# A change to a kernel

A Trainium2 kernel in raw Bass. Each change is traced through the code before it is run; then its result is given, and at the end why.

## The inputs

From the reference program:

~~~python
D_MODEL = 1024
BATCH = 1
SEQ = 512
DEPTH = 2
HEAD_DIM = 64
N_HEADS_SB = 4
N_HEADS_FOX = 4
DIL_PATTERNS = ((128, 1), (512, 4), (2048, 16))
N_HEADS_PER_DIL = 4
N_HEADS_DIL = N_HEADS_PER_DIL * len(DIL_PATTERNS)
N_HEADS_MEM = 4
N_MEM = 256
N_BRANCH = 4
Q_BLOCK = 128
ROPE_THETA = 10000.0
EPS = 1e-6
NEG_BIG = -1e4
W_SB = N_HEADS_SB * HEAD_DIM
W_FOX = N_HEADS_FOX * HEAD_DIM
W_DILQKV = N_HEADS_DIL * HEAD_DIM
W_DIL = N_HEADS_PER_DIL * HEAD_DIM
W_MEM = N_HEADS_MEM * HEAD_DIM
IN_SPLITS = (W_SB,) * 4 + (W_FOX,) * 4 + (N_HEADS_FOX,) + (W_DILQKV,) * 3 + (W_DIL, W_MEM, W_MEM, N_BRANCH * D_MODEL)
D_IN = 4 * W_SB + 4 * W_FOX + N_HEADS_FOX + 3 * W_DILQKV + W_DIL + 2 * W_MEM + N_BRANCH * D_MODEL
kernel_name = 'hybrid_sb_fox_dilated_mem_gated'
F32 = jnp.float32
_drawn_inputs = setup_inputs
def setup_inputs(seed: int = 0) -> dict:
    key = jax.random.key(seed)
    ks = jax.random.split(key, 13)
    def nrm(k, shape, fan_in):
        return jax.random.normal(k, shape, F32) * fan_in ** -0.5
    return {
        'x': jax.random.normal(ks[0], (BATCH, SEQ, D_MODEL), F32),
        'mem': jax.random.normal(ks[1], (BATCH, N_MEM, D_MODEL), F32),
        'ln_gain': 1.0 + 0.02 * jax.random.normal(ks[2], (DEPTH, D_MODEL), F32),
        'mem_ln_gain': 1.0 + 0.02 * jax.random.normal(ks[3], (DEPTH, D_MODEL), F32),
        'qk_gain': 1.0 + 0.02 * jax.random.normal(ks[4], (DEPTH, 6, HEAD_DIM), F32),
        'w_in': nrm(ks[5], (DEPTH, D_MODEL, D_IN), D_MODEL),
        'b_forget': jax.random.uniform(ks[6], (DEPTH, N_HEADS_FOX), F32, 2.0, 6.0),
        'w_mem_kv': nrm(ks[7], (DEPTH, D_MODEL, 2 * W_MEM), D_MODEL),
        'w_br_sb': nrm(ks[8], (DEPTH, W_SB, D_MODEL), W_SB),
        'w_br_fox': nrm(ks[9], (DEPTH, W_FOX, D_MODEL), W_FOX),
        'w_br_dil': nrm(ks[10], (DEPTH, W_DIL, D_MODEL), W_DIL),
        'w_br_mem': nrm(ks[11], (DEPTH, W_MEM, D_MODEL), W_MEM),
        'w_out': nrm(ks[12], (DEPTH, D_MODEL, D_MODEL), D_MODEL),
    }
def setup_inputs(seed=0):
    import zlib
    import numpy as np
    out = dict(_drawn_inputs(seed))
    spreads = {}
    factors = {'ln_gain': 5.208, 'mem_ln_gain': 8.0, 'qk_gain': 8.0}
    for name, (base, spread) in spreads.items():
        noise = np.random.default_rng([zlib.crc32(name.encode()), seed]).standard_normal(out[name].shape)
        drawn = base * np.exp(spread * noise) if base else spread * noise
        out[name] = __import__('jax').numpy.asarray(drawn.astype(out[name].dtype))
    for name, factor in factors.items():
        out[name] = (out[name] * factor).astype(out[name].dtype)
    return out
~~~

## The kernel

This version passes the check below. Parts that the changes do not touch are left out, as marked.

~~~python
from contextlib import ExitStack
import concourse.bass as bass
import numpy as np
from concourse import mybir
P = 128
D = 1024
S = 512
MEM = 256
DEPTH = 2
KT = D // P
HALF = KT // 2
TT = S // P
HD = 64
NH = 4
NG = 3
STRIDE = 4
ROPE_THETA = 10000.0
EPS = 1e-6
NEG = -1e30
EXP_CAP = 1e19
F_LOW = 32
BY_CLASS = 64
RAW_SLOTS = 4
SPLIT_SLOTS = 4
EARLY = SPLIT_SLOTS - 1
P_SLOTS = 3
ROOM_AT_END = 4
ROOM = 5
CONST_LOADS = 4 + 2 * DEPTH
F32 = mybir.dt.float32
F32R = mybir.dt.float32r
ALU = mybir.AluOpType
ACT = mybir.ActivationFunctionType
AX = mybir.AxisListType
DIL, SB, MM, FOX = "dil", "sb", "mem", "fox"
BRANCHES = (DIL, SB, MM, FOX)
W = NH * HD
COLS = {
# ... lines 39 to 44 left out
D_IN = GATE0 + 4 * D
GATE_ORDER = {SB: 0, FOX: 1, DIL: 2, MM: 3}
GAIN = {(FOX, "q"): 0, (FOX, "k"): 1, (DIL, "q"): 2, (DIL, "k"): 3, (MM, "q"): 4, (MM, "k"): 5}
OUT_BANK = (0, 1, 2, 0)
DIL_CHUNKS = 4
BLOCKS = {MM: (((0, 0, 2), (1, 2 * P, 2)), ((2, 0, 2), (3, 2 * P, 2))),
          FOX: (((3, 0, 4),), ((2, 0, 3), (0, 3 * P, 1)), ((1, 0, 2),))}
class Tile:
    def __init__(self, kind, branch, idx):
        self.kind, self.branch, self.idx = kind, branch, idx
        self.items = []
        self.n = 0
        self.width = MEM if kind in ("mk", "mv") else S
    @property
    def normed(self):
        return self.kind == "mk" or (self.kind in "qk" and self.branch != SB)
    @property
    def rope(self):
        return self.kind in "qk" and self.branch == DIL
    @property
    def raw(self):
        return self.kind not in ("g", "y", "o")
    @property
    def of_h(self):
        return self.kind not in ("mk", "mv", "y", "o")
def plan_layer():
    steps, tiles, stream = [], [], []
    def add(kind, *args):
        steps.append((kind, *args))
    def source(t):
        if t.kind in ("mk", "mv"):
            return [("kv", h, (t.idx + 2 * (t.kind == "mv")) * P) for h in range(2)]
        if t.kind == "g":
            return [("in", h, GATE0 + GATE_ORDER[t.branch] * D + t.idx * P) for h in range(2)]
        if t.kind == "y":
            return [(t.branch, 0, t.idx * P)]
        if t.kind == "o":
            return [("out", h, t.idx * P) for h in range(2)]
        return [("in", h, COLS[t.branch][t.kind] + t.idx * P) for h in range(2)]
    def source_tiles(item):
        return 2 if stream[item][0] in BRANCHES else HALF
    def new(kind, branch=None, idx=0):
        t = Tile(kind, branch, idx)
        t.n = len(tiles)
        for s in source(t):
            t.items.append(len(stream))
            stream.append(s)
        tiles.append(t)
        return t
    def row_scores(p):
        return [[("row", DIL, 2 * p + e, c + i) for i in range(2) for e in range(2)] for c in range(0, DIL_CHUNKS, 2)]
    def room():
        return [("room",)]
    def stick_breaking():
        order = [(p, j) for p in range(2) for j in reversed(range(TT))]
        def both(kind, s):
            return [(kind, *order[s], e) for e in range(2)]
# ... lines 102 to 148 left out
        def both(kind, s):
            return [(kind, *order[s], e) for e in range(2)]
# ... lines 151 to 165 left out
    def dense(group, others=(), lag=1):
        others = list(others)
        weight = sum(map(len, others))
        places = sum(source_tiles(n) for t in group for n in t.items)
        done = given = 0
        order = [(t, h, i) for t in group for h, item in enumerate(t.items) for i in range(source_tiles(item))]
        for t, h, i in order:
            item = t.items[h]
            if i == 0:
                add("split", item + SPLIT_SLOTS - 1)
            add("mm", t, h, i)
            done += 1
            while given * places < weight * done:
                unit = others.pop(0)
                steps.extend(unit)
                given += len(unit)
            if i < source_tiles(item) - 1:
                continue
            if h == 0:
                if waiting[2] and waiting[2][-1].normed:
                    add("low", waiting[2][-1])
                for r in waiting[5]:
                    add("post5", r)
                waiting[5] = []
                while waiting[2] and len(waiting[2]) >= max(lag, 1 + waiting[2][0].normed) and not (waiting[3] and waiting[3][-1].rope and waiting[2][0].rope):
                    waiting[3].append(waiting[2].pop(0))
                    add("post2", waiting[3][-1])
            if h == len(t.items) - 1:
                add("post1", t)
                for r in waiting[3]:
                    add("post3", r)
                for r in waiting[4]:
                    add("post4", r)
                waiting[5] = waiting[4]
                waiting[4] = [r for r in waiting[3] if r.rope]
                waiting[3] = []
                waiting[2].append(t)
    def pair_of(kind, b):
        return [new(kind, b, i) for i in range(2)]
    def named(*names):
        return [new(kind, MM if kind[0] == "m" else DIL, i) for kind, i in names]
    dense(named(("q", 0), ("k", 0), ("q", 2), ("k", 2), ("q", 4), ("k", 4), ("q", 1), ("k", 1)),
          [room(), [("x_sum",)]] + [room()] * 4 + [[("mem_square",)]] + [room()] * 2 + [[("mem_rest",)]] + [room()] * 2 + [[("mem_sum",)]] + [room()], lag=2)
    dense(named(("v", 0), ("q", 3), ("k", 3), ("v", 2), ("q", 5), ("k", 5), ("v", 4)),
          [room()] * 2 + [unit for c in range(4) for unit in
                          ([("mem_high", c)] + ([("mem_low", c - 1)] if c else []), room())] + [[("mem_low", 3)], room()], lag=2)
    dense(named(("v", 1), ("mk", 0), ("v", 3), ("mk", 1), ("v", 5), ("z", 0), ("mv", 0), ("z", 1), ("mv", 1)),
          [room()] * 2 + row_scores(0) + [room()] * 6 + row_scores(1) + [room()] * 3 + [[("max", DIL)]] + [room()] * 4, lag=2)
    dense([new(kind, SB, i) for i in range(2) for kind in "qkv"] + [new("f", FOX)] + pair_of("z", SB)
# ... lines 215 to 228 left out
    def __init__(self, sem, keys):
        self.sem = sem
        self.n = {k: i + 1 for i, k in enumerate(keys)}
        assert len(self.n) == len(keys)
    def of(self, key, ago=0):
        return self.sem, self.n[key] + (Signal.now - ago) * len(self.n)
    def before(self, key):
        n = self.of(key)[1] - 1
        return (self.sem, n) if n else None
class Ring:
    def __init__(self, n, users):
        self.n, self.users = n, users
        self.at = {u[0]: i for i, u in enumerate(users)}
    def slot(self, user):
        return (self.at[user] + Signal.now * len(self.users)) % self.n
    def before(self, user):
        i = self.at[user] - self.n
        if i >= 0:
            return self.users[i][1].of(self.users[i][2])
        return self.users[i][1].of(self.users[i][2], ago=1) if Signal.now else None
def constants():
    i = np.arange(P)
    k, q = i[:, None], i[None, :]
    pack = [
        k == q,
        np.ones((P, P)),
        k // HD == q // HD,
        k >= q,
        k < q,
        NEG * (k > q), NEG * (k >= q), NEG * (k < q), NEG * ((q > k) | ((q - k) % STRIDE != 0)),
        NEG * ((k > q) | ((q - k) % STRIDE != 0)),
    ]
    square = np.stack([np.broadcast_to(a, (P, P)).astype(np.float32) for a in pack], 1)
    pick = np.eye(NH, dtype=np.float32)
    inv = np.float32(ROPE_THETA) ** (-np.arange(HD // 2, dtype=np.float32) / np.float32(HD // 2))
    ang = inv.astype(np.float32)[:, None] * np.arange(S, dtype=np.float32)[None]
    cos, sin = np.cos(ang), np.sin(ang)
    rope = np.stack([np.concatenate([cos, cos] * 2), np.concatenate([-sin, sin] * 2)], 1)
    return dict(square=square, pick=pick, rope=rope.astype(np.float32))
IDENT, ONES, HEADSUM, LATER, EARLIER, M_CAUSAL, M_STRICT, M_BAND, M_COMB_T, M_COMB = range(10)
def build(nc, x_in, mem_in_dram, ln_gain, mem_ln_gain, qk_gain, w_in, b_forget, w_mem_kv, w_br, w_out,
          c_square, c_pick, c_rope, out):
    steps, tiles, stream = plan_layer()
    n_items = len(stream)
    all_items = DEPTH * n_items
    of_kind = lambda kind: [s[1:] for s in steps if s[0] == kind]
    x_dram = nc.dram_tensor("x_scratch", (P, KT * S), F32, kind="Internal").ap()
    ctx = ExitStack()
    with ctx:
        def sb(name, shape, dt=F32):
            return ctx.enter_context(nc.sbuf_tensor(name, shape, dt))
        def bank(name):
            return ctx.enter_context(nc.psum_tensor(name, [P, 512], F32))
        def sem(name):
            return ctx.enter_context(nc.semaphore(name))
        h_hi = sb("h_hi", [P, KT, S], F32R)
        h_lo = sb("h_lo", [P, KT, S], F32R)
        w_raw = sb("w_raw", [P, RAW_SLOTS, HALF * P])
# ... lines 287 to 295 left out
        mem_rstd_row = sb("mem_rstd_row", [P, MEM])
        silu_z = sb("silu_z", [P, 2, 2, S])
        raw = sb("raw", [P, 2, S])
        sig = sb("sig", [P, 2, S])
        probs = sb("probs", [P, P_SLOTS, S])
        square = sb("square", [P, 2, S])
        normed = sb("normed", [P, S])
        turned = sb("turned", [P, S])
        x_rstd_row = sb("x_rstd_row", [P, S])
        inv_den = sb("inv_den", [P, S])
        o_norm = sb("o_norm", [P, S])
# ... lines 307 to 315 left out
        eps, one, qk_g = small[:, 0:1], small[:, 1:2], small[:, 2:2 + DEPTH * 6]
        ones = one.to_broadcast((P, P))
        xT = v_dil[:, 0:KT * S].rearrange("p (k s) -> p k s", k=KT)
# ... lines 319 to 337 left out
        sbz = [v_dil[:, i * S:(i + 1) * S] for i in range(4)]
        sbt = [v_dil[:, (4 + i) * S:(5 + i) * S] for i in range(2)]
        sbs = [v_dil[:, (6 + i) * S:(7 + i) * S] for i in range(2)]
        normed_of = [normed[:, :], o_norm[:, :]]
        turned_of = [turned[:, :], inv_den[:, :]]
        acc = [inv_den, o_norm]
        turned_probs = [inv_den[:, :], v_dil[:, KT * S:(KT + 1) * S]]
        row_den = forget_col
        gated = [probs[:, i, :] for i in range(2)]
        mem_part = lambda c, k: slice(c % 2 * S + k * MEM, c % 2 * S + (k + 1) * MEM)
        rc = lambda c: rconst[:, c if c == IDENT else c - 1, :]
        f = lambda ap: ap.bitcast(F32)
        ident = f(rc(IDENT))
# ... lines 351 to 353 left out
        T = bank("turn")
        R = [bank("score0"), bank("score1")]
# ... lines 356 to 359 left out
        setup_pool = sem("setup_pool")
        x_loaded = [sem(f"x_loaded{kt}") for kt in range(KT)]
        first_squares = sem("first_squares")
        first_h_hi = sem("first_h_hi")
        first_h_lo = sem("first_h_lo")
        first_summed = sem("first_summed")
        x_last = sem("x_last")
        out_stored = sem("out_stored")
        mem_in = sem("mem_in")
        x_saved = sem("x_saved")
        x_back = sem("x_back")
        w_in_sem = [sem(f"w_in{i}") for i in range(RAW_SLOTS)]
        w_hi_ready, w_lo_ready, w_used = sem("w_hi_ready"), sem("w_lo_ready"), sem("w_used")
        def signal(name, keys):
            return Signal(sem(name), list(keys))
        def posts(i, test):
            return [s[1].n for s in steps if s[0] == f"post{i}" and test(s[1])]
        def last_y(t):
            return (t.kind, t.branch, t.idx) == ("y", FOX, KT - 1)
        def plain(t):
            return t.branch == SB and t.kind in ("q", "k")
# ... lines 381 to 390 left out
        mem_rstd = signal("mem_rstd", ["ln", "exp"])
# ... lines 392 to 470 left out
        def bank_taken(t):
            if t.raw:
                return (f_raw, "sum") if t.kind == "f" else (raw_ready, t.n)
            return {"g": (g_kept, t.n), "y": (y_gated, t.n), "o": (x_new, t.idx)}[t.kind]
        def raw_through(t):
            if t.kind == "z":
                return z_ready, t.n
            if t.kind == "f":
                return f_sum, "softplus"
            if t.n in v_turned.n:
                return v_turned, t.n
            return (normed_ready, t.n) if t.normed else (qk_lo_ready, t.n)
# ... lines 483 to 504 left out
        def in_out_bank(s):
            return s[0] == "row" and s[3] % 2 == 1
        turn_users, score_users, probs_users, turned_probs_users = [], [], [], []
# ... lines 508 to 510 left out
        for s in steps:
# ... lines 512 to 515 left out
            elif s[0] == "post2" and s[1].n in v_turned.n:
                (out_users[2] if s[1].n in in_other_bank else turn_users).append((s[1].n, v_ready, s[1].n))
            elif s == ("max", DIL):
                turn_users.append((("max", DIL, 0), max_kept, DIL))
                out_users[2].append((("max", DIL, 1), max_ready, DIL))
            elif s[0] == "mem_sum":
                turn_users.append(("mem_sum", mem_rstd, "ln"))
            elif s[0] == "row":
                (out_users[s[2] % 2] if in_out_bank(s) else score_users).append((s, row_max, s[1:]))
            elif s[0] == "col":
                score_users.append((s, s_masked, s[1:]))
                probs_users.append((s[1:], pv_done, s[1:]))
            elif s[0] == "sb_z":
# ... lines 529 to 546 left out
        turn_ring, score_ring, probs_ring = Ring(1, turn_users), Ring(2, score_users), Ring(P_SLOTS, probs_users)
# ... lines 548 to 551 left out
        def wait(eng, what):
            if what:
                eng.wait_ge(*what)
        def rows_of(h):
            return slice(h % 2 * HD, h % 2 * HD + HD)
        def den_rows(h):
            return rows_of(h + 1)
        def flat(ap):
            return ap.rearrange("p a s -> p (a s)")
        def item_width(g):
            return (2 if stream[g % n_items][0] in BRANCHES else HALF) * P
        def global_item(n):
            return Signal.now * n_items + n
        def turn_place(t):
            return A1 if t.n in in_other_bank else T
        def score_bank(s):
            return (O, A0)[s[2] % 2] if in_out_bank(s) else R[score_ring.slot(s)]
        def score_free(s):
            return (out_ring[s[2] % 2] if in_out_bank(s) else score_ring).before(s)
        def turn_place_free(t):
            return (out_ring[2] if t.n in in_other_bank else turn_ring).before(t.n)
        def rope_place(t):
            return rope_tiles.index(t.n) % 2 if t.rope else 0
        def normed_place(t):
            return normed_of[rope_place(t)]
        def square_parts(t):
            i = square_ring.slot(t.n)
            if t.rope or t.kind == "mk":
                return [part[:, i, 0:t.width] for part in (og_dil_hi, og_dil_lo)]
            if t.kind == "q" and t.branch == FOX:
                return [part[:, t.idx, :] for part in (sq_hi, sq_lo)]
            return [part[:, 4 + i, :] for part in (dq_hi, dq_lo)]
        def cosine_place(t):
            return probs[:, 1 + rope_place(t), :]
        def turned_place(t):
            return turned_of[rope_place(t)]
        def halves_there(t):
            i = rope_tiles.index(t.n)
            return halves_in[i % 2], 64 * (Signal.now * len(rope_tiles) // 2 + i // 2 + 1)
        def x_square_place(kt):
            return sig[:, kt % 2, :] if kt else turned[:, :]
        def mem_square_place(c):
            return probs[:, 0, :] if c == 2 else sig[:, c % 2, :]
        def sb_width(j):
            return S - j * P
        def sig_place(t):
            return sig_dil[:, t.idx, :] if (t.kind, t.branch) == ("g", DIL) else sig[:, sig_ring.slot(t.n), :]
        def qk_place(t):
            if t.kind == "mk":
                return mk_hi[:, t.idx, :], mk_lo[:, t.idx, :]
            hi, lo = (q_of if t.kind == "q" else k_of)[t.branch]
            i = t.idx + (k_first[t.branch] if t.kind == "k" else 0)
            return hi[:, i, :], lo[:, i, :]
        def in_order(t, kept, src):
            if t.branch == DIL and t.idx >= 2:
                return kept.rearrange("p (r u) -> p r u", r=STRIDE), src.rearrange("p (u r) -> p r u", r=STRIDE)
            return kept, src
        @block.sync
        def _(sp):
            def load_item(g):
                layer, n = divmod(g, n_items)
                name, half, col = stream[n]
                if name in BRANCHES:
                    src = w_br[name][layer, :, :, col:col + P]
                    dst = w_raw[:, g % RAW_SLOTS, 0:2 * P].rearrange("p (k c) -> p k c", k=2)
                else:
                    full = {"in": w_in, "kv": w_mem_kv, "out": w_out}[name]
                    src = full[layer, :, half * HALF:(half + 1) * HALF, col:col + P]
                    dst = w_raw[:, g % RAW_SLOTS, :].rearrange("p (k c) -> p k c", k=HALF)
                sp.dma_start(dst, src).then_inc(w_in_sem[g % RAW_SLOTS], 16)
            load_item(0)
            for kt in range(KT):
                sp.dma_start(xT[:, kt, :], x_in[:, kt, :]).then_inc(x_loaded[kt], 16)
                if kt == 0:
                    for l in range(DEPTH):
                        sp.dma_start(ln_all[:, l * KT:(l + 1) * KT], ln_gain[l, :, :]).then_inc(params_in, 16)
                if kt == 2:
                    load_item(1)
            for n in range(2, RAW_SLOTS):
                load_item(n)
            for l in range(DEPTH):
                for a in range(2):
                    sp.dma_start(qk_g[a * HD:(a + 1) * HD, 6 * l:6 * l + 6], qk_gain[l, :, :]).then_inc(const_in, 16)
            sp.dma_start(rope[:, :, :], c_rope).then_inc(const_in, 16)
            stage = flat(probs[:, :, :])
            sp.dma_start(stage[:, 0:P], c_square[:, IDENT, :]).then_inc(const_in, 16)
            sp.dma_start(stage[:, P:9 * P].rearrange("p (a b) -> p a b", b=P), c_square[:, HEADSUM:, :])\
                .then_inc(const_in, 16)
            sp.dma_start(stage[0:NH, 9 * P:9 * P + NH], c_pick).then_inc(const_in, 16)
            for n in range(RAW_SLOTS, RAW_SLOTS + EARLY):
                sp.wait_ge(w_lo_ready, n - RAW_SLOTS + 1)
                load_item(n)
            saves = {RAW_SLOTS + 4 + 2 * kt: kt for kt in range(KT)}
# ... lines 645 to 690 left out
        def _(pe):
            def mm(o, lhsT, rhs, start=False, stop=False):
                return nc.tensor.matmul(o, lhsT, rhs, start=start, stop=stop, skip_group_check=True)
            def three(o, wh, wl, xh, xl, start, stop):
                mm(o, wh, xh, start=start)
                mm(o, wh, xl)
                return mm(o, wl, xh, stop=stop)
            def three_twice(both, start):
                for part in range(3):
                    for o, wh, wl, xh, xl in both:
                        mm(o, wl if part == 2 else wh, xl if part == 1 else xh, start=start and part == 0)
            seen = {}
            def once(what):
                sem_, n = what
                if seen.get(sem_.num, 0) < n:
                    seen[sem_.num] = n
                    pe.wait_ge(sem_, n)
            for l in range(DEPTH):
# ... lines 709 to 723 left out
                        once((first_h_lo, kt + 1))
                    return h_hi[:, kt, :], h_lo[:, kt, :]
                def qk_there(kind, branch, idx):
                    once(qk_lo_ready.of(tile_at[kind, branch, idx]))
                for s in steps:
                    kind = s[0]
                    if kind == "x_sum":
                        once((setup, 2))
                        wait(pe, turn_ring.before("x_sum"))
                        if l:
                            pe.wait_ge(*x_summed.of(KT - 1, ago=1))
                        else:
                            pe.wait_ge(first_summed, KT - 1)
                        mm(T[:, :], ones, turned[:, :], start=True, stop=True).then_inc(x_total.sem, 1)
                    elif kind == "mem_sum":
                        wait(pe, turn_ring.before("mem_sum"))
                        pe.wait_ge(*mem_added.of(3))
                        for i in range(2):
                            last = mm(T[:, 0:MEM], ones, sig[:, 0, i * MEM:(i + 1) * MEM], start=i == 0, stop=i == 1)
                        last.then_inc(mem_total.sem, 1)
                    elif kind == "mm":
                        t, half, i = s[1:]
                        g = global_item(t.items[half])
                        o = dense_bank[dense_ring.slot(t.n)][:, 0:t.width]
                        parts = item_width(g) // P
                        if half == 0 and i == 0:
                            wait(pe, dense_ring.before(t.n))
                        if i == 0:
                            pe.wait_ge(w_lo_ready, g + 1)
                        xh, xl = operand(t, half * HALF + i)
                        wh = w_hi[:, g % SPLIT_SLOTS, i * P:(i + 1) * P]
# ... lines 755 to 839 left out
                        def products(at, width, tile, keys, queries):
                            key_tile = tile + k_first[b]
                            three_twice([(o_[:, at:at + width], kh[r_, key_tile, keys], kl[r_, key_tile, keys],
                                          qh[r_, tile, queries], ql[r_, tile, queries]) for h_, r_, o_ in both], at == 0)
                        def less_maximum(h_, o, row, stop=False):
                            return mm(o, pick[:, h_:h_ + 1].to_broadcast((P, P)), row, stop=stop)
# ... lines 846 to 872 left out
                        def values(v, i, tile):
                            once(v_ready.of(tile))
                            return (v[:, i, pair, 0:2, :] if h % 2 == 0 else v[:, i, pair, 1:3, :])\
                                .rearrange("p s c -> p (s c)")
# ... lines 877 to 967 left out
                    elif kind == "sb_pv":
# ... lines 969 to 977 left out
                        if j == TT - 1:
                            wait(pe, out_ring[0].before((SB, p)))
                        once(v_ready.of(tile_at["v", SB, p]))
                        for e_ in range(2):
# ... lines 982 to 985 left out
        def _(act):
            def first_split(j):
                act.wait_ge(w_in_sem[j], 16)
                act.activation(w_hi[:, j, :], w_raw[:, j, :], ACT.Copy).then_inc(w_hi_ready, 1)
            def first_high(kt):
                act.wait_ge(x_loaded[kt], 16)
                act.activation(h_hi[:, kt, :], xT[:, kt, :], ACT.Copy, scale=ln_all[:, kt:kt + 1]).then_inc(first_h_hi, 1)
            def first_square(kt):
                if kt >= 3:
                    act.wait_ge(first_summed, kt - 2)
                act.activation(x_square_place(kt), xT[:, kt, :], ACT.Square).then_inc(first_squares, 1)
            act.preload_act_table_set("natural_log_exp_and_others")
            first_split(0)
            act.wait_ge(params_in, 16 * DEPTH)
            first_high(0)
            first_high(1)
            first_square(0)
            first_high(2)
            first_split(1)
            for kt in range(3, KT):
                first_square(kt - 2)
                first_high(kt)
            first_split(2)
            first_square(KT - 2)
            first_square(KT - 1)
            act.wait_ge(setup, 2)
            for l in range(DEPTH):
                Signal.now = l
                def log_exp(t):
                    act.wait_ge(*sig_capped.of(t.n))
                    act.activation(sig_place(t), sig_place(t), ACT.Ln).then_inc(sig_ln.sem, 1)
                    act.wait_ge(*sig_ln.of(t.n))
                    act.activation(sig_place(t), sig_place(t), ACT.Exp, scale=-1.0).then_inc(sig_ready.sem, 1)
                for s in steps:
                    kind = s[0]
                    if kind == "split":
                        g = global_item(s[1])
                        if g >= all_items:
                            continue
                        act.wait_ge(w_in_sem[g % RAW_SLOTS], 16 * (g // RAW_SLOTS + 1))
                        if g >= SPLIT_SLOTS:
                            act.wait_ge(w_used, g - SPLIT_SLOTS + 1)
# ... lines 1028 to 1030 left out
                    elif kind == "post1" and s[1].kind == "o":
# ... lines 1032 to 1035 left out
                        act.activation(h_hi[:, kt, :], xT[:, kt, :], ACT.Copy,
                                       scale=ln_all[:, (l + 1) * KT + kt:(l + 1) * KT + kt + 1]).then_inc(h_hi_ready.sem, 1)
                        if kt >= 3:
                            act.wait_ge(*x_summed.of(kt - 2))
                        act.activation(x_square_place(kt), xT[:, kt, :], ACT.Square).then_inc(x_squares.sem, 1)
                    elif kind in ("mem_square", "mem_rest"):
                        act.wait_ge(mem_in, 64 * (l + 1))
                        for c in range(3) if kind == "mem_square" else (3,):
                            if c == 3:
                                act.wait_ge(*mem_added.of(1))
                            act.activation(mem_square_place(c), memT[:, c, :], ACT.Square).then_inc(mem_squared.sem, 1)
                    elif kind == "mem_sum":
                        act.wait_ge(*mem_total.of(0))
                        act.activation(mem_rstd_row[:, :], T[:, 0:MEM], ACT.Ln, scale=1.0 / D, bias=eps).then_inc(mem_rstd.sem, 1)
                        act.wait_ge(*mem_rstd.of("ln"))
                        act.activation(mem_rstd_row[:, :], mem_rstd_row[:, :], ACT.Exp, scale=-0.5).then_inc(mem_rstd.sem, 1)
                    elif kind == "x_sum":
                        act.wait_ge(*x_total.of(0))
                        act.activation(x_rstd_row[:, :], T[:, :], ACT.Ln, scale=1.0 / D, bias=eps)\
                            .then_inc(x_rstd.sem, 1)
                        act.wait_ge(*x_rstd.of("ln"))
                        act.activation(x_rstd_row[:, :], x_rstd_row[:, :], ACT.Exp, scale=-0.5).then_inc(x_rstd.sem, 1)
                    elif kind == "mem_high":
                        c = s[1]
# ... lines 1060 to 1063 left out
                    elif kind == "post1" and s[1].kind in ("z", "g"):
# ... lines 1065 to 1069 left out
                        else:
                            act.wait_ge(*g_kept.of(t.n))
                            src = sig_place(t)
                        act.activation(sig_place(t), src, ACT.Exp, scale=-1.0).then_inc(sig_exp.sem, 1)
                    elif kind == "post2" and s[1].kind in ("z", "g"):
                        log_exp(s[1])
# ... lines 1076 to 1186 left out
        def _(dve):
            dve.memset(eps, EPS).then_inc(setup, 1)
            dve.memset(one, 1.0).then_inc(setup, 1)
            def first_low(kt):
                dve.wait_ge(first_h_hi, kt + 1)
                dve.scalar_tensor_tensor(out=h_lo[:, kt, :], in0=xT[:, kt, :], scalar=ln_all[:, kt:kt + 1],
                                         in1=f(h_hi[:, kt, :]), op0=ALU.mult, op1=ALU.subtract).then_inc(first_h_lo, 1)
            def first_add(kt):
                dve.wait_ge(first_squares, kt + 1)
                if kt >= 2:
                    dve.wait_ge(first_summed, kt - 1)
                dve.tensor_tensor(turned[:, :], turned[:, :], x_square_place(kt), ALU.add).then_inc(first_summed, 1)
            dve.wait_ge(params_in, 16 * DEPTH)
            for kt in range(KT):
                first_low(kt)
                if kt >= 3:
                    first_add(kt - 2)
            first_add(KT - 2)
            first_add(KT - 1)
            def h_low(kt, layer):
                dve.wait_ge(*h_hi_ready.of(kt))
                dve.scalar_tensor_tensor(out=h_lo[:, kt, :], in0=xT[:, kt, :],
                                         scalar=ln_all[:, layer * KT + kt:layer * KT + kt + 1],
                                         in1=f(h_hi[:, kt, :]), op0=ALU.mult, op1=ALU.subtract).then_inc(h_lo_ready.sem, 1)
            def add_squares(kt):
                dve.wait_ge(*x_squares.of(kt))
                if kt >= 2:
                    dve.wait_ge(*x_summed.of(kt - 1))
                dve.tensor_tensor(turned[:, :], turned[:, :], x_square_place(kt), ALU.add).then_inc(x_summed.sem, 1)
            def constants_in_place():
                dve.wait_ge(const_in, 16 * CONST_LOADS)
                dve.wait_ge(setup_pool, 3)
                stage = flat(probs[:, :, :])
                for l in range(DEPTH):
                    last = dve.tensor_scalar(qk_g[:, 6 * l:6 * l + 6:2], qk_g[:, 6 * l:6 * l + 6:2], HD ** -0.5, None, ALU.mult)
                last.then_inc(setup, 1)
                dve.tensor_copy(rconst[:, :, :].rearrange("p a b -> p (a b)"), stage[:, 0:9 * P]).then_inc(setup, 1)
                dve.tensor_copy(pick[F_LOW:F_LOW + NH, 0:NH], stage[0:NH, 9 * P:9 * P + NH])
                dve.tensor_copy(pick[BY_CLASS:BY_CLASS + NH, NH:2 * NH], stage[0:NH, 9 * P:9 * P + NH])
                dve.tensor_copy(pick[0:NH, 0:NH], stage[0:NH, 9 * P:9 * P + NH]).then_inc(setup, 1)
                dve.wait_ge(setup, 5)
# ... lines 1228 to 1230 left out
                def cap(t):
                    dve.wait_ge(*sig_exp.of(t.n))
                    dve.tensor_scalar(sig_place(t), sig_place(t), EXP_CAP, 1.0, ALU.min, ALU.add)\
                        .then_inc(sig_capped.sem, 1)
# ... lines 1235 to 1384 left out
                        def masked(out_, a, mask):
                            part = by_tile[:, a:a + mask.shape[1], :]
                            return dve.tensor_tensor_reduce(out=part, in0=part, in1=mask, scale=-1.0, scalar=-NEG, op0=ALU.add,
                                                            op1=ALU.min, accum_out=out_)
# ... lines 1389 to 1419 left out
                        def masked(blocks, mask):
                            return dve.tensor_tensor(to[:, blocks, :], bank_[:, blocks, :], mask, ALU.add)
# ... lines 1422 to 1515 left out
        def _(pool):
            for padded in (pick[:, :], forget_r[:, :], negmax_r[:, :]):
                pool.memset(f(padded), 0.0).then_inc(setup_pool, 1)
            f_items = tiles[tile_at["f", FOX, 0]].items
            def low(g):
                pool.wait_ge(w_hi_ready, g + 1)
                if g % n_items in f_items:
                    by_tile = lambda ap: ap.rearrange("p (k c) -> p k c", c=P)
                    high, whole = by_tile(w_hi[:, g % SPLIT_SLOTS, :]), by_tile(w_raw[:, g % RAW_SLOTS, :])
                    pool.tensor_tensor(high[:, :, F_LOW:F_LOW + NH], whole[:, :, 0:NH], f(high[:, :, 0:NH]), ALU.subtract)\
                        .then_inc(w_lo_ready, 1)
                    return
                c = slice(0, item_width(g))
                pool.tensor_tensor(w_lo[:, g % SPLIT_SLOTS, c], w_raw[:, g % RAW_SLOTS, c],
                                   f(w_hi[:, g % SPLIT_SLOTS, c]), ALU.subtract).then_inc(w_lo_ready, 1)
            for g in range(EARLY):
                low(g)
            for l in range(DEPTH):
                Signal.now = l
                for s in steps:
                    kind = s[0]
                    if kind == "split":
                        g = global_item(s[1])
                        if g >= all_items:
                            continue
                        if g >= SPLIT_SLOTS:
                            pool.wait_ge(w_used, g - SPLIT_SLOTS + 1)
                        low(g)
                    elif kind == "post1" and (s[1].kind, s[1].branch, s[1].idx) == ("v", DIL, 0):
                        if l:
                            pool.wait_ge(x_saved, 16 * KT * l)
                            pool.wait_ge(*h_lo_ready.of(KT - 1, ago=1))
                            pool.wait_ge(*x_squares.of(KT - 1, ago=1))
                        pool.memset(v_dil[:, :].rearrange("p (a s c) -> p a s c", s=3, c=HD)[:, :, 1, :], 1.0)\
                            .then_inc(ones_set.sem, 1)
                    elif kind in ("mem_square", "mem_rest"):
                        for c in (1, 2) if kind == "mem_square" else (3,):
                            pool.wait_ge(*mem_squared.of(c))
                            if c >= 2:
                                pool.wait_ge(*mem_added.of(c - 1))
# ... lines 1556 to 1585 left out
                    elif kind == "og":
                        b, p = key = s[1:]
                        pool.wait_ge(*og_hi_ready.of(key))
                        pool.tensor_tensor(og[b][1][p], o_norm[:, :], f(og[b][0][p]), ALU.subtract)\
                            .then_inc(og_lo_ready.sem, 1)
                    elif kind == "sb_plus":
                        key = s[1:]
                        n = sb_n[key]
                        w = slice(0, sb_width(key[1]))
                        pool.wait_ge(*plus_hi.of(key))
                        pool.tensor_tensor(keep_lo[:, n % 4, w], sbs[n % 2][:, w], f(keep_hi[:, n % 4, w]), ALU.subtract)\
                            .then_inc(plus_lo.sem, 1)
def kernel(x, mem, ln_gain, mem_ln_gain, qk_gain, w_in, b_forget, w_mem_kv,
           w_br_sb, w_br_fox, w_br_dil, w_br_mem, w_out):
    import concourse.bacc as bacc
    from concourse.bass_utils import run_bass_kernel_spmd
    def features_down(g):
        return np.asarray(g).reshape(DEPTH, KT, P).transpose(0, 2, 1)
    def features_apart(t):
        return t.reshape(-1, KT, P).transpose(2, 1, 0)
    c = constants()
    arrays = {
        "x": features_apart(np.asarray(x)[0]), "mem": features_apart(np.asarray(mem)[0]).reshape(P, KT // 2, 2 * MEM),
        "ln_gain": features_down(ln_gain), "mem_ln_gain": features_down(mem_ln_gain),
        "qk_gain": np.asarray(qk_gain).transpose(0, 2, 1),
        "w_in": np.asarray(w_in), "b_forget": np.asarray(b_forget)[:, :, None], "w_mem_kv": np.asarray(w_mem_kv),
        "w_br_sb": np.asarray(w_br_sb), "w_br_fox": np.asarray(w_br_fox), "w_br_dil": np.asarray(w_br_dil),
        "w_br_mem": np.asarray(w_br_mem), "w_out": np.asarray(w_out),
        "c_square": c["square"], "c_pick": c["pick"], "c_rope": c["rope"],
    }
    arrays = {f"in_{k}": np.ascontiguousarray(v) for k, v in arrays.items()}
    nc = bacc.Bacc("TRN2", target_bir_lowering=False, num_devices=1)
    ap = {k[3:]: nc.dram_tensor(k, v.shape, mybir.dt.from_np(v.dtype), kind="ExternalInput").ap()
          for k, v in arrays.items()}
    result = nc.dram_tensor("result", (P, KT, S), F32, kind="ExternalOutput").ap()
    def rows_split(w):
        return w.rearrange("l (k p) c -> l p k c", p=P)
    build(nc, ap["x"], ap["mem"], ap["ln_gain"], ap["mem_ln_gain"], ap["qk_gain"], rows_split(ap["w_in"]),
          ap["b_forget"], rows_split(ap["w_mem_kv"]),
          {DIL: rows_split(ap["w_br_dil"]), SB: rows_split(ap["w_br_sb"]), MM: rows_split(ap["w_br_mem"]),
           FOX: rows_split(ap["w_br_fox"])},
          rows_split(ap["w_out"]), ap["c_square"], ap["c_pick"], ap["c_rope"], result)
    r = run_bass_kernel_spmd(nc, [arrays], core_ids=[0])
    return r.results[0]["result"].reshape(P, KT, S).transpose(2, 1, 0).reshape(1, S, D)
~~~

## The check

Each version is built for the chip and then run in the instruction-level simulator with its race detector on. The run must end, and the outputs must be finite and agree with the reference within bounds. A version can fail by a data race, a semaphore race, a deadlock, NaN or inf, wrong values, a read of memory that it has not written, or a refusal by the build. The simulator fills memory that was never written with NaN and refuses most reads of bytes that still belong to an earlier tile.

## Change 1, to the kernel above

~~~diff
--- before.py
+++ after.py
@@ -26,6 +26,7 @@
 P_SLOTS = 3
 ROOM_AT_END = 4
 ROOM = 5
+FIRST_ADDS = (2, 4, 1, 6, 7)
 CONST_LOADS = 4 + 2 * DEPTH
 F32 = mybir.dt.float32
 F32R = mybir.dt.float32r
@@ -205,7 +206,7 @@
     def named(*names):
         return [new(kind, MM if kind[0] == "m" else DIL, i) for kind, i in names]
     dense(named(("q", 0), ("k", 0), ("q", 2), ("k", 2), ("q", 4), ("k", 4), ("q", 1), ("k", 1)),
-          [room(), [("x_sum",)]] + [room()] * 4 + [[("mem_square",)]] + [room()] * 2 + [[("mem_rest",)]] + [room()] * 2 + [[("mem_sum",)]] + [room()], lag=2)
+          [room()] * 2 + [[("x_sum",)]] + [room()] * 3 + [[("mem_square",)]] + [room()] * 2 + [[("mem_rest",)]] + [room()] * 2 + [[("mem_sum",)]] + [room()] * 4, lag=2)
     dense(named(("v", 0), ("q", 3), ("k", 3), ("v", 2), ("q", 5), ("k", 5), ("v", 4)),
           [room()] * 2 + [unit for c in range(4) for unit in
                           ([("mem_high", c)] + ([("mem_low", c - 1)] if c else []), room())] + [[("mem_low", 3)], room()], lag=2)
@@ -266,7 +267,7 @@
     rope = np.stack([np.concatenate([cos, cos] * 2), np.concatenate([-sin, sin] * 2)], 1)
     return dict(square=square, pick=pick, rope=rope.astype(np.float32))
 IDENT, ONES, HEADSUM, LATER, EARLIER, M_CAUSAL, M_STRICT, M_BAND, M_COMB_T, M_COMB = range(10)
-def build(nc, x_in, mem_in_dram, ln_gain, mem_ln_gain, qk_gain, w_in, b_forget, w_mem_kv, w_br, w_out,
+def build(nc, x_in, mem_in_dram, ln_gain, mem_ln_gain, qk_gain, w_items, b_forget,
           c_square, c_pick, c_rope, out):
     steps, tiles, stream = plan_layer()
     n_items = len(stream)
@@ -341,6 +342,8 @@
         normed_of = [normed[:, :], o_norm[:, :]]
         turned_of = [turned[:, :], inv_den[:, :]]
         acc = [inv_den, o_norm]
+        first_square_place = [turned[:, :], sig[:, 0, :], sig[:, 1, :], normed[:, :], o_norm[:, :], inv_den[:, :],
+                              square[:, 0, :], square[:, 1, :]]
         turned_probs = [inv_den[:, :], v_dil[:, KT * S:(KT + 1) * S]]
         row_den = forget_col
         gated = [probs[:, i, :] for i in range(2)]
@@ -363,6 +366,7 @@
         first_h_hi = sem("first_h_hi")
         first_h_lo = sem("first_h_lo")
         first_summed = sem("first_summed")
+        first_odd_summed = sem("first_odd_summed")
         x_last = sem("x_last")
         out_stored = sem("out_stored")
         mem_in = sem("mem_in")
@@ -519,7 +523,7 @@
                 turn_users.append((("max", DIL, 0), max_kept, DIL))
                 out_users[2].append((("max", DIL, 1), max_ready, DIL))
             elif s[0] == "mem_sum":
-                turn_users.append(("mem_sum", mem_rstd, "ln"))
+                score_users.append((s, mem_rstd, "ln"))
             elif s[0] == "row":
                 (out_users[s[2] % 2] if in_out_bank(s) else score_users).append((s, row_max, s[1:]))
             elif s[0] == "col":
@@ -610,15 +614,8 @@
         def _(sp):
             def load_item(g):
                 layer, n = divmod(g, n_items)
-                name, half, col = stream[n]
-                if name in BRANCHES:
-                    src = w_br[name][layer, :, :, col:col + P]
-                    dst = w_raw[:, g % RAW_SLOTS, 0:2 * P].rearrange("p (k c) -> p k c", k=2)
-                else:
-                    full = {"in": w_in, "kv": w_mem_kv, "out": w_out}[name]
-                    src = full[layer, :, half * HALF:(half + 1) * HALF, col:col + P]
-                    dst = w_raw[:, g % RAW_SLOTS, :].rearrange("p (k c) -> p k c", k=HALF)
-                sp.dma_start(dst, src).then_inc(w_in_sem[g % RAW_SLOTS], 16)
+                c = slice(0, item_width(g))
+                sp.dma_start(w_raw[:, g % RAW_SLOTS, c], w_items[layer, n, :, c]).then_inc(w_in_sem[g % RAW_SLOTS], 16)
             load_item(0)
             for kt in range(KT):
                 sp.dma_start(xT[:, kt, :], x_in[:, kt, :]).then_inc(x_loaded[kt], 16)
@@ -733,13 +730,13 @@
                         if l:
                             pe.wait_ge(*x_summed.of(KT - 1, ago=1))
                         else:
-                            pe.wait_ge(first_summed, KT - 1)
+                            pe.wait_ge(first_summed, len(FIRST_ADDS))
                         mm(T[:, :], ones, turned[:, :], start=True, stop=True).then_inc(x_total.sem, 1)
                     elif kind == "mem_sum":
-                        wait(pe, turn_ring.before("mem_sum"))
+                        wait(pe, score_ring.before(s))
                         pe.wait_ge(*mem_added.of(3))
                         for i in range(2):
-                            last = mm(T[:, 0:MEM], ones, sig[:, 0, i * MEM:(i + 1) * MEM], start=i == 0, stop=i == 1)
+                            last = mm(R[score_ring.slot(s)][:, 0:MEM], ones, sig[:, 0, i * MEM:(i + 1) * MEM], start=i == 0, stop=i == 1)
                         last.then_inc(mem_total.sem, 1)
                     elif kind == "mm":
                         t, half, i = s[1:]
@@ -991,9 +988,7 @@
                 act.wait_ge(x_loaded[kt], 16)
                 act.activation(h_hi[:, kt, :], xT[:, kt, :], ACT.Copy, scale=ln_all[:, kt:kt + 1]).then_inc(first_h_hi, 1)
             def first_square(kt):
-                if kt >= 3:
-                    act.wait_ge(first_summed, kt - 2)
-                act.activation(x_square_place(kt), xT[:, kt, :], ACT.Square).then_inc(first_squares, 1)
+                act.activation(first_square_place[kt], xT[:, kt, :], ACT.Square).then_inc(first_squares, 1)
             act.preload_act_table_set("natural_log_exp_and_others")
             first_split(0)
             act.wait_ge(params_in, 16 * DEPTH)
@@ -1001,13 +996,15 @@
             first_high(1)
             first_square(0)
             first_high(2)
+            first_square(1)
             first_split(1)
-            for kt in range(3, KT):
-                first_square(kt - 2)
+            for kt in range(3, KT - 1):
                 first_high(kt)
+                first_square(kt - 1)
+            first_square(KT - 2)
+            first_high(KT - 1)
+            first_square(KT - 1)
             first_split(2)
-            first_square(KT - 2)
-            first_square(KT - 1)
             act.wait_ge(setup, 2)
             for l in range(DEPTH):
                 Signal.now = l
@@ -1046,7 +1043,7 @@
                             act.activation(mem_square_place(c), memT[:, c, :], ACT.Square).then_inc(mem_squared.sem, 1)
                     elif kind == "mem_sum":
                         act.wait_ge(*mem_total.of(0))
-                        act.activation(mem_rstd_row[:, :], T[:, 0:MEM], ACT.Ln, scale=1.0 / D, bias=eps).then_inc(mem_rstd.sem, 1)
+                        act.activation(mem_rstd_row[:, :], R[score_ring.slot(s)][:, 0:MEM], ACT.Ln, scale=1.0 / D, bias=eps).then_inc(mem_rstd.sem, 1)
                         act.wait_ge(*mem_rstd.of("ln"))
                         act.activation(mem_rstd_row[:, :], mem_rstd_row[:, :], ACT.Exp, scale=-0.5).then_inc(mem_rstd.sem, 1)
                     elif kind == "x_sum":
@@ -1193,15 +1190,19 @@
                                          in1=f(h_hi[:, kt, :]), op0=ALU.mult, op1=ALU.subtract).then_inc(first_h_lo, 1)
             def first_add(kt):
                 dve.wait_ge(first_squares, kt + 1)
-                if kt >= 2:
-                    dve.wait_ge(first_summed, kt - 1)
-                dve.tensor_tensor(turned[:, :], turned[:, :], x_square_place(kt), ALU.add).then_inc(first_summed, 1)
+                n = FIRST_ADDS.index(kt)
+                if n:
+                    dve.wait_ge(first_summed, n)
+                dve.tensor_tensor(turned[:, :], turned[:, :], first_square_place[kt], ALU.add).then_inc(first_summed, 1)
             dve.wait_ge(params_in, 16 * DEPTH)
             for kt in range(KT):
+                if kt == KT - 1:
+                    dve.wait_ge(first_odd_summed, 2)
+                    first_add(1)
+                    first_add(KT - 2)
                 first_low(kt)
-                if kt >= 3:
-                    first_add(kt - 2)
-            first_add(KT - 2)
+                if kt in (3, 5):
+                    first_add(kt - 1)
             first_add(KT - 1)
             def h_low(kt, layer):
                 dve.wait_ge(*h_hi_ready.of(kt))
@@ -1529,6 +1530,13 @@
                 pool.tensor_tensor(w_lo[:, g % SPLIT_SLOTS, c], w_raw[:, g % RAW_SLOTS, c],
                                    f(w_hi[:, g % SPLIT_SLOTS, c]), ALU.subtract).then_inc(w_lo_ready, 1)
             for g in range(EARLY):
+                if g == EARLY - 1:
+                    for n, kt in enumerate((3, 5)):
+                        pool.wait_ge(first_squares, kt + 1)
+                        if n:
+                            pool.wait_ge(first_odd_summed, n)
+                        pool.tensor_tensor(first_square_place[1], first_square_place[1], first_square_place[kt], ALU.add)\
+                            .then_inc(first_odd_summed, 1)
                 low(g)
             for l in range(DEPTH):
                 Signal.now = l
@@ -1603,14 +1611,20 @@
         return np.asarray(g).reshape(DEPTH, KT, P).transpose(0, 2, 1)
     def features_apart(t):
         return t.reshape(-1, KT, P).transpose(2, 1, 0)
+    weights = {"in": w_in, "kv": w_mem_kv, "out": w_out, DIL: w_br_dil, SB: w_br_sb, MM: w_br_mem, FOX: w_br_fox}
+    stream = plan_layer()[2]
+    items = np.zeros((DEPTH, len(stream), P, HALF, P), np.float32)
+    for n, (name, half, col) in enumerate(stream):
+        tall = 2 if name in BRANCHES else HALF
+        by_feature = np.asarray(weights[name]).reshape(DEPTH, -1, P, weights[name].shape[-1])
+        items[:, n, :, 0:tall] = by_feature[:, half * tall:(half + 1) * tall, :, col:col + P].transpose(0, 2, 1, 3)
+    items = items.reshape(DEPTH, len(stream), P, HALF * P)
     c = constants()
     arrays = {
         "x": features_apart(np.asarray(x)[0]), "mem": features_apart(np.asarray(mem)[0]).reshape(P, KT // 2, 2 * MEM),
         "ln_gain": features_down(ln_gain), "mem_ln_gain": features_down(mem_ln_gain),
         "qk_gain": np.asarray(qk_gain).transpose(0, 2, 1),
-        "w_in": np.asarray(w_in), "b_forget": np.asarray(b_forget)[:, :, None], "w_mem_kv": np.asarray(w_mem_kv),
-        "w_br_sb": np.asarray(w_br_sb), "w_br_fox": np.asarray(w_br_fox), "w_br_dil": np.asarray(w_br_dil),
-        "w_br_mem": np.asarray(w_br_mem), "w_out": np.asarray(w_out),
+        "w_items": items, "b_forget": np.asarray(b_forget)[:, :, None],
         "c_square": c["square"], "c_pick": c["pick"], "c_rope": c["rope"],
     }
     arrays = {f"in_{k}": np.ascontiguousarray(v) for k, v in arrays.items()}
@@ -1618,12 +1632,7 @@
     ap = {k[3:]: nc.dram_tensor(k, v.shape, mybir.dt.from_np(v.dtype), kind="ExternalInput").ap()
           for k, v in arrays.items()}
     result = nc.dram_tensor("result", (P, KT, S), F32, kind="ExternalOutput").ap()
-    def rows_split(w):
-        return w.rearrange("l (k p) c -> l p k c", p=P)
-    build(nc, ap["x"], ap["mem"], ap["ln_gain"], ap["mem_ln_gain"], ap["qk_gain"], rows_split(ap["w_in"]),
-          ap["b_forget"], rows_split(ap["w_mem_kv"]),
-          {DIL: rows_split(ap["w_br_dil"]), SB: rows_split(ap["w_br_sb"]), MM: rows_split(ap["w_br_mem"]),
-           FOX: rows_split(ap["w_br_fox"])},
-          rows_split(ap["w_out"]), ap["c_square"], ap["c_pick"], ap["c_rope"], result)
+    build(nc, ap["x"], ap["mem"], ap["ln_gain"], ap["mem_ln_gain"], ap["qk_gain"], ap["w_items"], ap["b_forget"],
+          ap["c_square"], ap["c_pick"], ap["c_rope"], result)
     r = run_bass_kernel_spmd(nc, [arrays], core_ids=[0])
     return r.results[0]["result"].reshape(P, KT, S).transpose(2, 1, 0).reshape(1, S, D)
~~~

### Trace

1. Hunks in order.
 - `FIRST_ADDS = (2, 4, 1, 6, 7)`, a new constant.
 - First dense group: `x_sum` moves one place later among the `room` units, and three `room` units are added at the end.
 - `build` signature: `w_items` replaces `w_in`, `w_mem_kv`, `w_br`, `w_out`.
 - `first_square_place`: eight [P, S] places in `turned`, `sig`, `normed`, `o_norm`, `inv_den`, `square`. New semaphore `first_odd_summed`.
 - `mem_sum` leaves `turn_ring` (bank T) for `score_ring` (R[0], R[1]).
 - `load_item` reads `w_items[layer, n, :, c]`.
 - PE: `x_sum` waits for 5 adds; `mem_sum` writes an R bank. ACT: preamble order, no waits in `first_square`, `mem_sum` reads R.
 - DVE: five adds instead of seven. Pool: two adds before `low(2)`.
 - Host: weights packed per stream item; arguments changed.

2. Schedule. Eight tiles of 2 items of 4 give `places` = 64. The units are 2 + 1 + 3 + 1 + 2 + 1 + 2 + 1 + 4 = 17. Unit k goes out at the first `done` with `64*k < 17*done`. `x_sum` is k=2: 128 < 136 at done 8. `mem_square` is k=6: 384 < 391 at done 23. `mem_rest` is k=9: done 34. `mem_sum` is k=12: done 46. At done 64 all 17 are out. Does `x_sum` now fall behind `post1` of the first q tile, where a consumer might wait for `x_rstd` on the engine that makes it? At done 8 the `while given * places < weight * done` loop runs before `add("post1", t)`, so `x_sum` is still first. The margin is zero places, but the order holds.

3. ACT preamble. Highs go 0, 1, 2, 3, 4, 5, 6, 7 and squares go 0, 1, 2, 3, 4, 5, 6, 7: `first_square(1)` follows `first_high(2)`; the loop 3..6 gives squares 2..5; then square 6, high 7, square 7. Each square follows its own high, which has waited `x_loaded[kt]`. Splits go 0, 1, 2. So `first_squares >= kt + 1` names square kt exactly. Are the removed waits owed? They protected alternating `sig` slots; the eight new places are disjoint, so no preamble write replaces a pending value. All are F32 [P, S] in SBUF, legal for ACT, DVE and Pool.

4. Adds. DVE: kt=3 runs `first_add(2)`, n=0, waits squares 3. That also covers square 0 in `turned`. kt=5 runs `first_add(4)`, n=1, waits squares 5 and `first_summed` 1. kt=7 waits `first_odd_summed` 2, then `first_add(1)` with n=2 and `first_add(6)` with n=3, squares 7. After `first_low(7)` comes `first_add(7)` with n=4, squares 8. Final count 5, matching PE's `len(FIRST_ADDS)`. Pool: n=0 adds square 3 to square 1 after squares >= 4; n=1 waits squares >= 6 and odd 1, then adds square 5. The total is 0+2+4+(1+3+5)+6+7, each once.

5. Do the preamble engines form a cycle? ACT waits only for loads and, at the end of its preamble, for `setup` 2, which DVE's first two memsets raise. Pool at g=2 waits for ACT squares, having already issued `low(0)` and `low(1)`. SP's early loads wait for `w_lo_ready` 1, 2, 3, after all x loads have been issued. DVE waits for Pool's two adds; Pool waits for nothing from DVE there. No cycle. The cross-engine RAW on `sig[:, 0, :]` is closed by `dve.wait_ge(first_odd_summed, 2)`. Pool's own second read is held by the odd count, the wait that the Trainium skill asks for between dependent engine instructions.

6. Reuse of the new places. Could a layer-0 step overwrite `normed`, `inv_den`, `o_norm`, `sig` or `square` too early? ACT at `x_sum` waits `x_total`; PE raised that after `first_summed` 5, which follows Pool's odd count 2. DVE itself waited odd 2 before its step work. `x_sum` precedes every post and `mem_square`, whose writes go to `sig[:, 0, :]`, `sig[:, 1, :]` and `probs[:, 0, :]`. Pool's first step write to these places, the `mem_square` add into `sig[:, 0, :]`, waits for `mem_squared`, which ACT raises only after `x_total`. The last DVE reads of `square` are covered for ACT by count 5. In layer 1 the unchanged `x_summed` path with `x_square_place` applies.

7. `probs[:, 0, :]` also holds staged constants. `mem_square` moved from done 28 (14 units before: 384 < 392) to done 23. Does ACT write it before DVE copies `stage`? `post2` of tile 0 comes at done 20: two tiles wait then and lag is 2. Its ACT and PE lines, and the call of `constants_in_place`, are partly left out. No printed line shows the overwrite earlier than the copy, and none closes it completely. It remains a moderate risk.

8. `mem_in` placement. At done 23 the mm is in item 5 and split 8 has been issued, so `w_lo_ready` can reach 9 and SP can issue item 12. Item 13 needs split 9, behind `mem_square` on ACT. At old done 28 it was one item further. A mem load behind item 13 would deadlock; the SP lines are left out, so nothing printed establishes that.

9. Score ring. `("mem_sum",)` is the key appended as `s`, and PE and ACT both look up the same `s`. In layer 0 it is user 0, slot 0, with no wait; user 2 waits `mem_rstd` "ln", after ACT's Ln has read the bank. In layer 1, i = -2 picks the last layer's second-last user with `ago=1`; slot `len % 2` equals that of global index len-2. Slots of later users shift by parity, but slot and wait come from the same ring. PE's two matmuls into [:, 0:MEM] begin with `start=i == 0`, which the Trainium skill's PSUM page describes as clearing the bank's written bits; no earlier live group shares that ring slot. T loses only its `mem_sum` user, and both accesses moved.

10. `mem_sum` chain at done 46: PE waits `mem_added.of(3)`, raised for `mem_rest` at done 34. ACT's c=3 square waits `mem_added.of(1)`, made in `mem_square`. Order on every engine is `mem_square`, `mem_rest`, `mem_sum`; the later `mem_high` remains in the next group. No backward dependence appears.

11. Packing. Tall weights reshape to (2, 8, 128, cols); half*4 to half*4+4 and col to col+128, transposed (0, 2, 1, 3), give (2, 128, 4, 128). Branches reshape to (2, 2, 128, 1024) with half 0 and tall 2, filling 0:2. Row p flattened is tile-major, the same as the old `(k c)` destination. `c` is 0:512 or 0:256 by `item_width`, so the zeros are not loaded. The increment remains 16 per item on the slot's semaphore. Name keys equal `stream` names; `ap["w_items"]` matches `in_w_items`.

12. No SBUF tensor is added, only one semaphore. A remaining wait for seven counts on `first_summed` would hang, but every printed use is updated.

13. Weighing: sums, counts, ring, packing and preamble close. The riskiest new access is ACT's and Pool's use of `normed`, `inv_den` and `square` as square places, closed by `first_odd_summed` 2 and PE's wait for 5 before `x_total`. The unproved items are the earlier `mem_square` against staged `probs` and against the mem load's place. The forecast is a pass.

Verdict before the run: it passes the check (chance of passing: 83 in 100).

### Result

The version passed the check. It also gave the right result on a Trainium2 chip.

## Why change 1 passed

A near version deadlocked:

~~~text
DeadlockException: Deadlock detected!
simulate(): machine quiescent with 10 timeline(s) still parked — deadlock:
  Core 0: ACT waits for DVE, DVE waits for ACT.
  Core 0: ACT is stuck at I-8396 (Activation, kernel.py:1077): raw_ready (Sem137) is 0 and must be >= 1. DVE I-11362 (TensorTensor, kernel.py:1269) would add 1, but DVE is stuck at it; 89 more instructions would add to it.
  Core 0: DVE is stuck at I-11362 (TensorTensor, kernel.py:1269): x_rstd (Sem174) is 0 and must be >= 2. ACT I-8406 (Activation, kernel.py:1051) would add 1, but comes 6 instructions after I-8396, where ACT is stuck; 3 more instructions would add to it.
[cut]
~~~

From that version to this one (the hunks that bear on the fault; 6 others are left out):

~~~diff
--- before.py
+++ after.py
@@ -206,5 +207,5 @@
         return [new(kind, MM if kind[0] == "m" else DIL, i) for kind, i in names]
     dense(named(("q", 0), ("k", 0), ("q", 2), ("k", 2), ("q", 4), ("k", 4), ("q", 1), ("k", 1)),
-          [room(), [("x_sum",)], room(), [("x_sum_first",)]] + [room()] * 2 + [[("mem_square",)]] + [room()] * 2 + [[("mem_rest",)]] + [room()] * 2 + [[("mem_sum",)]] + [room()], lag=2)
+          [room()] * 2 + [[("x_sum",)]] + [room()] * 3 + [[("mem_square",)]] + [room()] * 2 + [[("mem_rest",)]] + [room()] * 2 + [[("mem_sum",)]] + [room()] * 4, lag=2)
     dense(named(("v", 0), ("q", 3), ("k", 3), ("v", 2), ("q", 5), ("k", 5), ("v", 4)),
           [room()] * 2 + [unit for c in range(4) for unit in
@@ -723,7 +725,5 @@
                 for s in steps:
                     kind = s[0]
-                    if kind in ("x_sum", "x_sum_first"):
-                        if (kind == "x_sum") != bool(l):
-                            continue
+                    if kind == "x_sum":
                         once((setup, 2))
                         wait(pe, turn_ring.before("x_sum"))
@@ -1045,7 +1047,5 @@
                         act.wait_ge(*mem_rstd.of("ln"))
                         act.activation(mem_rstd_row[:, :], mem_rstd_row[:, :], ACT.Exp, scale=-0.5).then_inc(mem_rstd.sem, 1)
-                    elif kind in ("x_sum", "x_sum_first"):
-                        if (kind == "x_sum") != bool(l):
-                            continue
+                    elif kind == "x_sum":
                         act.wait_ge(*x_total.of(0))
                         act.activation(x_rstd_row[:, :], T[:, :], ACT.Ln, scale=1.0 / D, bias=eps)\
~~~

The easiest place to break is the position of `("x_sum",)` in the first `dense` call. There are 64 places, and unit k goes out once `64*k < weight*done`. Here `x_sum` is unit 2 of 17, so it goes out at done 8 (128 < 136; at done 7, 128 < 119 fails). At done 8 the `while given * places < weight * done` loop still runs before `add("post1", t)` for the first q tile, so ACT makes `x_rstd` before that tile's post work.

The near version has 14 units. Its layer-0 sum, `x_sum_first`, is unit 3 and goes out at done 14 (192 < 196), after that `post1`. The message shows the cycle: DVE I-11362 waits for `x_rstd` >= 2, while ACT I-8396 waits for the `raw_ready` that this instruction would add. ACT I-8406, which would raise `x_rstd`, comes 6 instructions after I-8396. That I-8396 and I-11362 belong to the first tile's post work is inferred from `raw_ready`, which is still 0 and must be >= 1; their lines are left out.

The starting kernel was protected by `x_sum` as unit 1 of 14, at done 5 (64 < 70). The deciding rule comes from the code and the message: on an in-order engine the producer of `x_rstd` must stand before a wait whose other side needs `x_rstd`.

The trace in hindsight. The forecast was right. Step 2 decided it: it counted `x_sum` at done 8, ahead of `post1`, with a margin of "zero places". The recount agrees: with one unit fewer, 128 < 128 fails and `x_sum` would slip behind `post1`. Step 13 ranked the square places and not this margin as the riskiest access. Steps 7 and 8 rested on left-out lines; the chip result and the pass show no failure from the earlier `mem_square` against staged `probs` or from the mem load's place.

To carry over. When units are added to or moved in a proportionally interleaved list, recompute the exact place where each producer is emitted and compare it with the first step whose engines wait for its result, since even trailing filler units shift that place.
